# A change to a kernel

A Trainium2 kernel in raw Bass. Each change is traced through the code before it is run; then its result is given, and at the end why.

## The inputs

From the reference program:

~~~python
D_MODEL = 1024
BATCH = 1
SEQ = 512
DEPTH = 2
HEAD_DIM = 64
H_A = D_MODEL // HEAD_DIM
KV_A = 4
G_A = H_A // KV_A
WINDOW_A = 128
BLOCK_A = 128
H_B = D_MODEL // HEAD_DIM
DILATED_GROUPS = ((128, 1), (512, 4), (2048, 16))
N_GROUPS_B = len(DILATED_GROUPS)
BLOCK_B = 64
D_FF = -(-8 * D_MODEL // (3 * 256)) * 256
RMS_EPS = 1e-6
NEG = -1e30
CTX_LEN = 256
GRID_W = 64
F_GROUPS = 4
F_GROUP_DIM = D_MODEL // 16
F_WIDTH = F_GROUPS * F_GROUP_DIM
G_HEADS = 4
G_HEAD_DIM = D_MODEL // 16
G_WIDTH = G_HEADS * G_HEAD_DIM
CHUNK = 128
A_HEADS = 8
A_NOPE = D_MODEL // 16
A_ROPE = D_MODEL // 32
A_V = D_MODEL // 16
A_QK = A_NOPE + A_ROPE
A_WIDTH = A_HEADS * A_V
Q_LORA = D_MODEL // 4
KV_LORA = D_MODEL // 8
MIX_WIDTH = F_WIDTH + G_WIDTH + A_WIDTH
IN_WIDTH = 2 * F_WIDTH + 3 * G_WIDTH + Q_LORA + KV_LORA + A_ROPE + A_WIDTH
ROPE_BASE = 10000.0
EPS = 1e-6
Q_BLOCK = 128
_drawn_inputs = setup_inputs
def setup_inputs(seed=0):
    out = dict(first_inputs(seed))
    for name, value in second_inputs(seed + 1).items():
        if name != "x":
            out[name + "_2"] = value
    return out
def setup_inputs(seed=0):
    import zlib
    import numpy as np
    out = dict(_drawn_inputs(seed))
    spreads = {}
    factors = {'norm_mix': 4.547,
     'sink_a': 4.811,
     'norm_final': 2.728,
     'ctx_2': 8.0,
     'c_ctx_2': 3.093,
     'b_mod_2': 5.935,
     'norm_g_2': 7.586,
     'g_ln_g_2': 8.0,
     'g_bs_2': 8.0,
     'q_a_g_2': 8.0,
     'w_uq_2': 3.103,
     'kv_a_g_2': 8.0,
     'q_norm_g_2': 8.0,
     'k_norm_g_2': 8.0}
    for name, (base, spread) in spreads.items():
        noise = np.random.default_rng([zlib.crc32(name.encode()), seed]).standard_normal(out[name].shape)
        drawn = base * np.exp(spread * noise) if base else spread * noise
        out[name] = __import__('jax').numpy.asarray(drawn.astype(out[name].dtype))
    for name, factor in factors.items():
        out[name] = (out[name] * factor).astype(out[name].dtype)
    return out
~~~

## The kernel

This version passes the check below. Parts that the changes do not touch are left out, as marked.

~~~python
import numpy as np
from concourse import bass, mybir
from concourse.alu_op_type import AluOpType as ALU
F32 = mybir.dt.float32
F32R = mybir.dt.float32r
ACT = mybir.ActivationFunctionType
AX = mybir.AxisListType
P = 128
D_MODEL = 1024
KT = D_MODEL // P
SEQ = 512
TT = SEQ // P
CTX = 256
ALLT = SEQ + CTX
NT = ALLT // P
EPS = 1e-6
HD = 64
D_FF = 2816
FT = D_FF // P
WIN = 128
DIL = 4
MT = 3 * KT
A_HEADS, A_NOPE, A_ROPE, A_V = 8, 64, 32, 64
# ... lines 24 to 29 stand in the diff
    v = lambda i, g: [("bv", g, i, half) for half in range(2)]
    first = []
    for g in range(3):
        first += [("bq", g, 0), ("bk", g, 0)] + v(0, g)
# ... lines 34 to 69 left out
class Core:
    def __init__(self, nc, io, V_):
        self.nc, self.io, self.V_ = nc, io, V_
        self.T, self.V, self.A, self.G, self.S = nc.tensor, nc.vector, nc.scalar, nc.gpsimd, nc.sync
# ... lines 74 to 82 stand in the diff
        self.ones = sb("ones", [P, P])
        self.hint = sb("hint", [P, 3])
        self.vec = sb("vec", [P, io["vec"].shape[1]])
        self.slope = sb("slope", [P, 32])
        self.modsum = sb("modsum", [P, 2, MT, 2])
        self.modv = sb("modv", [P, 2, MT, 2])
        self.amul = sb("amul", [P, 2, KT, 2])
        self.r_tok = sb("r_tok", [P, 3, NT])
        self.rows = sb("rows", [P, SEQ + ALLT])
        self.RB1, self.RB = self.rows[:, 0:SEQ], self.rows[:, SEQ:SEQ + ALLT]
        self.sq = sb("sq", [P, 2, ALLT])
        self.top = self.offset = (nc.sbuf_base + 127) // 256 * 256 + 128
        self.landed = [nc.alloc_semaphore(f"w_landed{i}") for i in range(RING)]
# ... lines 96 to 109 left out
        self.h_high = Count(nc, "h_high")
# ... lines 111 to 113 left out
    def sb(self, name, shape, dt=F32):
        return self.nc.alloc_sbuf_tensor(name, shape, dt)
    def ctx(self, name, shape, dt=F32):
        size = int(np.prod(shape[1:])) * 4
        t = self.nc.alloc_sbuf_tensor_at(name, shape, dt, offset=self.offset)
        self.offset += (size + 31) // 32 * 32
        return t
    def vcol(self, name, i=0):
# ... lines 122 to 131 stand in the diff
    def mm3(self, out, wh, wl, ah, al, start, stop, w_is_lhs=True, shared=False):
        T, skip = self.T, dict(skip_group_check=True) if shared else {}
        if w_is_lhs:
            T.matmul(out, wh, ah, start=start, stop=False)
            T.matmul(out, wh, al, start=False, stop=False)
            return T.matmul(out, wl, ah, start=False, stop=stop)
        T.matmul(out, ah, wh, start=start, stop=False, **skip)
# ... lines 139 to 146 stand in the diff
            if lows is not None:
                self.T.wait_ge(self.h_low.h, lows + k + 1)
            ins = self.mm3(out, wh[:, k, :], wl[:, k, :], h[0][:, k, :], h[1][:, k, :], k == 0, k == KT - 1)
        return ins
# ... lines 151 to 162 left out
def sync_stream(c, mods, da):
    S, w = c.S, c.io["wstream"]
    for n in range(1, NB):
        if n == 8:
# ... lines 167 to 173 stand in the diff
    turns = {y.n0 + 18 + LEAD: y for y in layers}
    at = {o.n0 + o.block[m] + 1 + LEAD: (o, m) for o in outs for m in range(1, KT)}
    for n in range(BY_VECTOR, NB):
        if n == BY_VECTOR:
            G.wait_ge(c.w_low, BY_VECTOR)
        if n in at:
            out, m = at[n]
            out.gpsimd(m)
# ... lines 182 to 188 stand in the diff
    def __init__(self, c, h, e):
        self.c, self.h = c, h
        self.sq0, self.ad0 = c.squared.take(KT), c.sq_added.take(KT - 1)
        self.hh0, self.hl0 = c.h_high.take(KT), c.h_low.take(KT)
        self.roots = TokenRoots(c, e, c.RB[:, 0:SEQ], 2, 5)
    def sync(self):
        c = self.c
        S = c.S
        for i, (k0, k1) in enumerate(X_PIECES):
            S.dma_start(c.x[:, k0:k1, :], c.io["x"][:, k0:k1, :]).then_inc(c.d_x[i], 16)
        S.dma_start(c.ident[:, :], c.io["ident"]).then_inc(c.d_const, 16)
        S.dma_start(c.slope[:, :], c.io["slope"]).then_inc(c.d_const, 16)
# ... lines 201 to 205 left out
    def tensor_sum(self):
        c = self.c
        c.T.wait_ge(c.sq_added.h, self.ad0 + KT - 1)
        self.roots.tensor_sums()
# ... lines 210 to 216 stand in the diff
        V, gain = c.V, c.vcol("norm_mix", 0)
        V.memset(c.ones[:, :], 1.0).then_inc(c.ones_set, 1)
        V.wait_ge(c.d_vec, 16)
        for k in range(KT):
# ... lines 221 to 226 left out
        for k in range(1, KT):
            V.wait_ge(c.squared.h, self.sq0 + k + 1)
            if k >= 2:
                V.wait_ge(c.sq_added.h, self.ad0 + k - 1)
            V.tensor_tensor(c.RB[:, 0:SEQ], c.RB[:, 0:SEQ], c.sq[:, k % 2, 0:SEQ], ALU.add).then_inc(c.sq_added.h, 1)
        self.roots.vector()
    def scalar(self):
# ... lines 234 to 240 stand in the diff
        for i, (k0, k1) in enumerate(X_PIECES):
            A.wait_ge(c.d_x[i], 16)
            for k in range(k0, k1):
                A.activation(h[0][:, k, :], c.x[:, k, :], ACT.Copy, scale=gain[:, k:k + 1]).then_inc(c.h_high.h, 1)
# ... lines 245 to 248 left out
        for k in range(KT):
            if k >= 3:
                A.wait_ge(c.sq_added.h, self.ad0 + k - 2)
            to = c.RB[:, 0:SEQ] if k == 0 else c.sq[:, k % 2, 0:SEQ]
# ... lines 253 to 255 left out
class OutProjection:
    def __init__(self, c, n0, nk, act, act_low, order, h, gain, norder, banks=(0, 1), spare=None, late=False):
        self.c, self.n0, self.nk, self.nb, self.act, self.act_low, self.order = c, n0, nk, nk, act, act_low, order
# ... lines 259 to 271 left out
        if h is not None:
            self.sq0, self.ss0, self.add0 = c.squared.take(KT), c.summed.take(1), c.sq_added.take(KT - 1)
            self.slots = [c.sq[:, :, :].rearrange("p a n -> p (a n)")[:, i * SEQ:(i + 1) * SEQ] for i in range(3)]
# ... lines 275 to 305 left out
    def tensor_close(self):
# ... lines 307 to 309 left out
        c.sum_rows(0, c.RB1[:, :], True, True).then_inc(c.summed.h, 1)
    def gpsimd(self, m):
        c = self.c
        c.G.wait_ge(c.squared.h, self.sq0 + m + 1)
        if m >= 2:
            c.G.wait_ge(c.sq_added.h, self.add0 + m - 1)
        c.G.tensor_tensor(c.RB1[:, :], c.RB1[:, :], self.slots[m % 3], ALU.add).then_inc(c.sq_added.h, 1)
    def vector(self, mods=None, context=None):
        c = self.c
        V = c.V
# ... lines 320 to 351 left out
    def add_squares(self, m):
# ... lines 353 to 356 left out
        c.V.tensor_tensor(c.RB[:, 0:SEQ], c.RB[:, 0:SEQ], c.sq[:, m % 2, 0:SEQ], ALU.add)
        c.V.tensor_tensor(c.RB1[:, :], c.RB1[:, :], self.sqg[m % 2][:, :], ALU.add).then_inc(c.sq_added.h, 1)
# ... lines 359 to 381 left out
    def norm(self, m):
        c, h = self.c, self.h
        A = c.A
        A.wait_ge(c.x_added.h, self.x0 + m + 1)
        if h is not None:
            xin = self.norder(c.x[:, m, :])
            A.activation(h[0][:, m, :], xin, ACT.Copy, scale=self.gain[:, m:m + 1]).then_inc(c.h_high.h, 1)
            if m >= 4:
                A.wait_ge(c.sq_added.h, self.add0 + m - 3)
            A.activation(self.slots[m % 3] if m else c.RB1[:, :], xin, ACT.Square).then_inc(c.squared.h, 1)
        else:
            if m >= 3:
                A.wait_ge(c.sq_added.h, self.add0 + m - 2)
            to = (c.RB[:, 0:SEQ], c.RB1[:, :]) if m == 0 else (c.sq[:, m % 2, 0:SEQ], self.sqg[m % 2][:, :])
            A.activation(to[0], c.x[:, m, :], ACT.Square)
            A.activation(to[1], c.x[:, m, :], ACT.Square, scale=self.gain[:, m:m + 1]).then_inc(c.squared.h, 1)
class FinalNorm:
    def __init__(self, c, out, gain, e):
# ... lines 400 to 403 left out
        self.spread_from = [c.sq[:, i, 0:SEQ].rearrange("p (t n) -> p t n", t=TT) for i in range(2)]
    def tensor_sums(self):
        c = self.c
        c.T.wait_ge(c.sq_added.h, self.add0 + KT - 1)
        for i, src in enumerate((c.RB, c.RB1)):
# ... lines 409 to 426 left out
        V, r = c.V, c.r_tok
# ... lines 428 to 438 left out
        A, r = c.A, c.r_tok
# ... lines 440 to 442 left out
    def scalar_keep_gain(self):
        c, e = self.c, self.e
        c.A.wait_ge(e.gain_spread.h, self.ss0 + 1)
        c.A.activation(c.RB1[:, :], c.ps[:, 6, :], ACT.Copy).then_inc(e.gain_kept.h, 1)
# ... lines 447 to 449 left out
    def vector_update(self, x0):
        c = self.c
        V, RB1 = c.V, c.RB1[:, :]
        V.wait_ge(self.e.gain_kept.h, self.cp0 + 1)
        for k in range(KT):
            V.scalar_tensor_tensor(c.x[:, k, :], c.x[:, k, :], self.gain[:, k:k + 1], RB1, ALU.mult,
                                   ALU.mult).then_inc(c.x_added.h, 1)
class WindowAttention:
    UNITS = 32
# ... lines 459 to 464 stand in the diff
        self.qT = [c.ctx(f"qT{i}", [P, SEQ]) for i in range(2)]
        self.vS = c.ctx("vS", [P, TT, 256])
        self.sinks = c.ctx("sinks", [P, 64])
        self.prob = [c.ctx(f"wprob{i}", [P, 2, 3 * P]) for i in range(2)]
# ... lines 469 to 474 left out
        self.osb = c.ctx("wosb", [P, SEQ])
# ... lines 476 to 482 left out
        self.spread, self.spread_out, self.out_normed = sem("spread"), sem("spread_out"), sem("out_normed")
# ... lines 484 to 497 left out
    def tensor(self, out):
        c = self.c
        T, ps, n0 = c.T, c.ps, self.n0
# ... lines 501 to 521 left out
        for u in range(self.UNITS + 2):
# ... lines 523 to 535 left out
            if u == 28:
                T.wait_ge(self.evacuated, 10)
                T.wait_ge(self.spread_out, 6)
# ... lines 539 to 543 left out
    def slices(self, a, b):
        c = self.c
        for i in range(a, b):
            x, k = i // 8, i % 8
            n = self.n0 + 4 + x
            if k == 0:
                c.T.wait_ge(c.w_low, n + 1)
                c.T.wait_ge(self.evacuated, x + 1)
                for tile in range(8):
                    if self.spread_chunk(tile) == x:
                        c.T.wait_ge(self.spread_out, tile + 1)
# ... lines 555 to 583 left out
    def sum_values(self, u):
        T, tile, (b, lo, nk) = self.c.T, u // 4, self.keys(u)
        T.wait_ge(self.copied, u + 1)
        if b == 0 and tile >= 2:
            T.wait_ge(self.out_normed, tile - 1)
# ... lines 589 to 594 left out
    def spread_out_of(self, tile):
# ... lines 596 to 598 left out
        if tile == 7:
            c.T.wait_ge(self.spread_out, 7)
# ... lines 601 to 613 left out
        V = c.V
# ... lines 615 to 636 left out
    def bias_and_max(self, u):
        c, tile, (b, lo, nk) = self.c, u // 4, self.keys(u)
        V, off = c.V, P * (lo - b + 1)
# ... lines 640 to 644 left out
        for e in range(2):
            V.tensor_tensor_reduce(self.prob[u % 2][:, e, 0:nk * P], c.ps[:, e, 0:nk * P],
                                   self.bias[tile % 2][e][:, off:off + nk * P], -(HD ** -0.5), 3e38, ALU.add, ALU.min,
# ... lines 648 to 660 left out
        V, den = self.c.V, self.den[tile % 2][:, :]
# ... lines 662 to 669 left out
    def norm_out(self, tile):
        V = self.c.V
        V.wait_ge(self.summed_v, 4 * tile + 4)
        V.wait_ge(self.spread_out, tile + 1)
        if tile:
            V.wait_ge(self.out_high, tile)
        V.tensor_tensor(self.osb[:, :], self.c.ps[:, 4 + tile % 2, :], self.RD[:, :], ALU.mult).then_inc(self.out_normed, 1)
    def low_out(self, tile):
        V, cols = self.c.V, slice(tile * SEQ, (tile + 1) * SEQ)
        V.wait_ge(self.out_high, tile + 1)
        V.tensor_tensor(self.al[:, cols], self.osb[:, :], self.ah[:, cols].bitcast(F32), ALU.subtract).then_inc(self.out_low, 1)
    def make_bias(self, tile):
# ... lines 682 to 684 left out
        for e in range(2):
            ins = c.A.activation(self.bias[tile % 2][e][:, :], self.dist[:, :], ACT.Copy,
# ... lines 687 to 689 left out
        A, par, (b, lo, nk) = self.c.A, u // 4 % 2, self.keys(u)
# ... lines 691 to 697 left out
    def scalar(self):
        c, n0 = self.c, self.n0
        A = c.A
        A.dma_start(self.dist[:, :], c.io["dist0"]).then_inc(self.d_tables, 16)
        A.dma_start(self.sinks[:, :], c.io["sinks"]).then_inc(self.d_tables, 16)
# ... lines 703 to 711 left out
        A.activation(c.RB[:, 0:SEQ], c.ps[:, 5, :], ACT.Copy).then_inc(self.r_out, 1)
        A.wait_ge(roots.e.tokens_inverted.h, roots.ti0 + 1)
        A.wait_ge(c.w_used, n0 + 3)
        for t in range(TT):
            ins = A.activation(self.vS[:, t, :], c.flat(0, t * 256, 256), ACT.Copy, scale=c.r_tok[:, 0, t:t + 1])
# ... lines 717 to 719 left out
        for u in range(self.UNITS + 4):
# ... lines 721 to 727 left out
            if u % 4 == 2 and u > 4:
                tile = u // 4 - 1
                A.wait_ge(self.out_normed, tile + 1)
                A.activation(self.ah[:, tile * SEQ:(tile + 1) * SEQ], self.osb[:, :], ACT.Copy).then_inc(self.out_high, 1)
# ... lines 732 to 738 left out
    def copy_spread(self, tile):
        c = self.c
        c.A.wait_ge(self.spread, tile + 1)
        if tile:
            c.A.wait_ge(self.out_normed, tile)
        c.A.activation(self.RD[:, :], c.ps[:, 6 + self.spread_chunk(tile) % 2, :], ACT.Copy).then_inc(self.spread_out, 1)
    def free_banks(self):
        self.c.T.wait_ge(self.biased, 64)
class DilatedAttention:
    NK = 4 * P
    NB = 5 * HD + 2 * P
    UNITS = 32
    def __init__(self, c, n0, h, ah, al, x_done, before):
        self.c, self.n0, self.h, self.ah, self.al, self.x_done, self.before = c, n0, h, ah, al, x_done, before
        self.dist = c.ctx("dist1", [P, self.NB + DIL + P])
        self.bias = c.ctx("bias1", [P, 2, self.NB])
        qT_at = c.offset
# ... lines 756 to 759 left out
        main = c.sq[:, :, 0:self.NK]
        late = c.nc.alloc_sbuf_tensor_at("dprob_late", [P, 2, self.NK], F32, offset=qT_at)[:, :, :]
        self.prob = [late if u > 28 and u % 2 else main for u in range(self.UNITS)]
        self.probT = c.ctx("dprobT", [P, 2, self.NK])
        self.near = [c.ctx(f"dnear{i}", [P, TT, 2, 2]) for i in range(2)]
        self.nm = [c.ctx(f"dnm{i}", [P, DIL, 2]) for i in range(2)]
        self.den = [c.ctx(f"dden{i}", [P, DIL, 2]) for i in range(2)]
        self.masked = c.ctx("dmasked", [P, TT, DIL, 4])
        self.low = c.ctx("dlow", [P, DIL, 2])
# ... lines 769 to 775 stand in the diff
        self.evacuated, self.bias_made = sem("evacuated"), sem("bias_made")
        self.scored, self.biased, self.exped, self.turned = sem("scored"), sem("biased"), sem("exped"), sem("turned")
        self.copied0, self.copied1, self.summed_v = sem("copied0"), sem("copied1"), sem("summed_v")
        self.near_masked, self.exchanged = sem("near_masked"), sem("exchanged")
        self.part_made, self.part_exped = sem("part_made"), sem("part_exped")
        self.inverse, self.spread, self.spread_out = sem("inverse"), sem("spread"), sem("spread_out")
        self.out_read, self.out_normed = sem("out_read"), sem("out_normed")
# ... lines 783 to 785 left out
        blocks = self.first + [b for s in self.steps for b in s]
        self.chunks, self.chunk_at = [], {}
        for i, b in enumerate(blocks):
            if b[0] in ("bq", "bk") or (b[0] == "bv" and b[3] == 0):
                self.chunk_at[b[0:3]] = len(self.chunks)
                self.chunks.append((b[0:3], n0 + i))
# ... lines 792 to 797 stand in the diff
                if b[0:2] == ("bv", 0) and b[3] == 1:
                    self.moved_at[u] = b[2]
    def banks(self, x):
        (what, g, i), _ = self.chunks[x]
        if what == "bv":
# ... lines 803 to 807 left out
    def by_block(ap):
        return ap.rearrange("p (i r) -> p r i", r=DIL)
    @staticmethod
    def by_residue(ap):
        return ap.rearrange("p (r i) -> p r i", r=DIL)
    def dense(self, n, block):
# ... lines 814 to 818 left out
        if block[0] == "bv":
# ... lines 820 to 835 left out
    def tensor(self, out):
        c = self.c
        T, n = c.T, self.n0
        for i, b in enumerate(self.first):
# ... lines 840 to 848 left out
            if b[0:2] == ("bv", 2):
# ... lines 850 to 852 left out
        for u in range(self.UNITS):
# ... lines 854 to 858 left out
            for i, b in enumerate(self.steps[u]):
# ... lines 860 to 885 left out
    def scores(self, u):
# ... lines 887 to 895 left out
        pieces = [(0, at, k0, n) for at, k0, n in near] + [(g, (g + 1) * P, r * P, P) for g in (1, 2)]
        for g, at, k0, n in pieces:
            for e in range(2):
                rows = slice(HD * e, HD * e + HD)
                ins = T.matmul(c.ps[:, e, at:at + n], self.qT[par][g][rows, r * P:(r + 1) * P],
                               self.kT[par][g][rows, k0:k0 + n], start=True, stop=True)
        ins.then_inc(self.scored, 1)
    def turn_probs(self, u):
# ... lines 904 to 907 left out
        if u >= 4:
            T.wait_ge(self.spread_out, 2 * (u // 4))
        cols = (0, P, 2 * P, 3 * P) if r < 3 else (P, 0, 2 * P, 3 * P)
        for e in range(2):
            T.wait_ge(self.exped, 4 * u + 2 * e + 2)
            for k, at in enumerate(cols):
                ins = T.transpose(c.ps[:, 2 + e, k * P:(k + 1) * P], self.prob[u][:, e, at:at + P], c.ident[:, :])
            ins.then_inc(self.turned, 1)
    def sum_values(self, u):
# ... lines 917 to 920 left out
        if r == 0:
            v = max(self.chunk_at[("bv", g, tile // 2)] for g in range(1, 3))
# ... lines 923 to 927 left out
        for i, value in enumerate(values):
# ... lines 929 to 952 left out
    def evacuate(self, x):
        c = self.c
        V, (what, n) = c.V, self.chunks[x]
        kind, g, i = what
        if kind == "bv":
# ... lines 958 to 964 left out
        else:
# ... lines 966 to 968 left out
            if g == 0:
                dst, src, r = self.by_block(dst), self.by_residue(src), self.by_residue(r)
            V.tensor_tensor(dst, src, r, ALU.mult).then_inc(self.evacuated, 1)
    def sync(self, n):
        S = self.c.S
        if n in self.moves:
            i, b = self.moves[n]
            S.wait_ge(self.evacuated, self.chunk_at[("bv", 0, i)] + 1)
            for r in range(DIL):
                S.dma_start(self.vS[i % 2][0][r:P:DIL, b, :],
                            self.vE[i % 2][32 * b:32 * b + 32, r, :]).then_inc(self.d_blocks, 16)
    def edge_values(self, i):
        V, vS, vE = self.c.V, self.vS[i % 2][0], self.vE[i % 2]
# ... lines 982 to 986 left out
    def made_by(self, n):
        return sum(1 for what, m in self.chunks if m + (2 if what[0] == "bv" else 1) <= n)
    def vector(self):
        c = self.c
        V, n, x = c.V, self.n0 + len(self.first), 0
# ... lines 992 to 1033 left out
    def bias_and_max(self, u):
        c, V, r, par = self.c, self.c.V, u % 4, u // 4 % 2
        lo, hi = ((0, 3 * HD), (0, 4 * HD), (0, 4 * HD), (HD, 4 * HD))[r]
        off = HD if r < 3 else -HD
# ... lines 1038 to 1041 left out
        for e in range(2):
            V.tensor_tensor_reduce(self.prob[u][:, e, lo:hi], c.ps[:, e, lo:hi], self.bias[:, e, lo + off:hi + off],
# ... lines 1044 to 1053 left out
        V = self.c.V
# ... lines 1055 to 1063 left out
        V, nm, low, part = self.c.V, self.nm[tile % 2][:, :, :], self.low[:, :, :], self.part
# ... lines 1065 to 1071 left out
        V, par = self.c.V, tile % 2
# ... lines 1073 to 1086 left out
        for a in range(2):
            ins = V.tensor_copy(self.rden[a][:, :, :], part[:, a].rearrange("p r e -> p (r e)").unsqueeze(2).broadcast_to([P, 8, HD]))
        ins.then_inc(self.inverse, 1)
    def norm_out(self, tile):
# ... lines 1091 to 1100 stand in the diff
        V.tensor_tensor(self.al[:, cols], self.osb[:, :], self.ah[:, cols].bitcast(F32), ALU.subtract).then_inc(self.out_low, 1)
    def make_bias(self, tile):
        A = self.c.A
        if tile:
            A.wait_ge(self.biased, 16 * tile)
        for e in range(2):
            ins = A.activation(self.bias[:, e, :], self.dist[:, 0:self.NB], ACT.Copy,
# ... lines 1108 to 1113 left out
    def scalar(self):
        c = self.c
        A = c.A
        A.wait_ge(c.x_added.h, self.x_done)
        A.dma_start(self.dist[:, :], c.io["dist1"]).then_inc(self.d_table, 16)
# ... lines 1119 to 1122 left out
        self.splits(n + RING - 1)
        for u in range(self.UNITS):
            tile, between, blocks = u // 4, u % 4 == 0 and u, len(self.steps[u])
# ... lines 1126 to 1128 left out
            self.splits(n + RING)
            if between:
                self.splits(n + RING + 1)
                self.copy_spread(tile - 1)
            self.splits(n + RING - 1 + max(blocks, 1))
# ... lines 1134 to 1139 left out
            n += blocks
# ... lines 1141 to 1148 left out
        A, r, par = self.c.A, u % 4, u // 4 % 2
# ... lines 1150 to 1158 left out
    def copy_second(self, u):
# ... lines 1160 to 1163 left out
        c.A.activation(self.probT[:, 1, :], c.ps[:, 3, :], ACT.Copy).then_inc(self.copied1, 1)
    def weigh(self, tile):
        A, part = self.c.A, self.part[:, :, :, :]
        A.wait_ge(self.part_made, tile + 1)
        A.activation(part, part, ACT.Exp, scale=-1.0).then_inc(self.part_exped, 1)
# ... lines 1169 to 1175 stand in the diff
        A.activation(self.osb[:, :], ps[:, 2, :], ACT.Copy).then_inc(self.spread_out, 1)
    def high_out(self, tile):
        A = self.c.A
        A.wait_ge(self.out_normed, tile + 1)
        A.activation(self.ah[:, tile * SEQ:(tile + 1) * SEQ], self.osb[:, :], ACT.Copy).then_inc(self.out_high, 1)
class ContextNorm:
# ... lines 1182 to 1191 left out
    def vector(self):
        c = self.c
        V = c.V
        for k in range(1, KT):
# ... lines 1196 to 1198 left out
            V.tensor_tensor(self.rb, self.rb, c.sq[:, k % 2, SEQ:ALLT], ALU.add).then_inc(self.sq_added, 1)
# ... lines 1200 to 1205 left out
        c, y, V = self.c, self.layer, self.c.V
# ... lines 1207 to 1214 left out
        c, y, A = self.c, self.layer, self.c.A
# ... lines 1216 to 1219 left out
    def load(self):
        c = self.c
        c.A.wait_ge(self.mods.done, MOD_ROWS)
        c.A.dma_start(c.y[:, :, :], c.io["ctx"]).then_inc(c.d_y, 16)
    def scalar(self):
        c = self.c
        A = c.A
        A.wait_ge(c.d_y, 16)
        for k in range(KT):
            if k >= 3:
                A.wait_ge(self.sq_added, k - 2)
            A.activation(self.rb if k == 0 else c.sq[:, k % 2, SEQ:ALLT], c.y[:, k, :], ACT.Square).then_inc(self.squared, 1)
# ... lines 1232 to 1234 left out
        c.A.activation(self.rb, c.flat(2, 0, CTX), ACT.Sqrt, bias=EPS, scale=1.0 / D_MODEL).then_inc(self.rooted, 1)
class VectorMods:
    def __init__(self, c, l, name, late_products):
# ... lines 1238 to 1240 left out
        self.products = c.sq[:, :, :].rearrange("p a n -> p (a n)")[:, 0:D_MODEL]
# ... lines 1242 to 1246 left out
    def sync(self):
        self.c.S.dma_start(self.cond, self.c.io["cond"]).then_inc(self.d_cond, 16)
    def load(self, i):
# ... lines 1250 to 1252 left out
        c.A.dma_start(self.rows[:, i % 2, :], c.io["wmod"][MOD_ROWS * self.l + i]).then_inc(self.d_rows[i % 2], 16)
# ... lines 1254 to 1259 left out
        V = c.V
# ... lines 1261 to 1269 left out
class SwiGlu:
    def __init__(self, c, n0, name, h, l, before):
        self.c, self.n0, self.h = c, n0, h
        self.before = before
# ... lines 1274 to 1302 left out
        V, rb = c.V, c.RB[:, 0:SEQ]
# ... lines 1304 to 1319 left out
    def scalar(self):
        c = self.c
        A = c.A
        for j in range(FT):
# ... lines 1324 to 1332 left out
            A.activation(self.mh[:, j * SEQ:(j + 1) * SEQ], self.ur[i][:, :], ACT.Copy).then_inc(self.m_high, 1)
def vector_modulation(c):
    V, vec, V_ = c.V, c.vec, c.V_
# ... lines 1336 to 1351 left out
class Layer:
    def __init__(self, c, l, n0, sems, final):
        self.c, self.l, self.n0, self.final, self.e = c, l, n0, final, sems
        nc = c.nc
        self.both = l == 0
        self.nt = NT if self.both else TT
        self.nq = self.nt * P
        self.pieces = ((0, SEQ), (SEQ, CTX))[:2 if self.both else 1]
# ... lines 1360 to 1366 stand in the diff
            self.hx, self.hy = [a[:, :, 0:SEQ] for a in h], [a[:, :, SEQ:ALLT] for a in h]
        h_end = c.offset
        self.ag = c.ctx(L + "ag", [P, 4, ALLT])
        self.spare = c.offset
# ... lines 1371 to 1373 left out
        stage1 = c.offset
        self.tmp = c.ctx(L + "tmp", [P, 3, ALLT])
        self.sqv = nc.alloc_sbuf_tensor_at(L + "sqv", [P, NT, 4, HD], F32, offset=stage1)
# ... lines 1377 to 1385 left out
        after = c.offset
        c.offset = stage1 + (2 * A_HEADS * ALLT + NT * A_HEADS * A_V) * 4
# ... lines 1388 to 1396 left out
        self.tables_end = c.offset
        c.offset = after
# ... lines 1399 to 1401 left out
        at = lambda name, shape, off, dt=F32: nc.alloc_sbuf_tensor_at(L + name, shape, dt, offset=off)
        self.m_hi = at("m_hi", [P, KT, ALLT], h_end - 2 * KT * ALLT * 4, F32R)
        self.m_lo = at("m_lo", [P, KT, ALLT], h_end - KT * ALLT * 4, F32R)
        ua, ub = h_end - KT * ALLT * 4 - 4 * ALLT * 4, h_end - 4 * ALLT * 4
        self.U = at("U", [P, 2, 2, ALLT], ua)
        self.F_ = at("F", [P, 2, ALLT], ub)
        self.wuq = at("wuq", [P, 2, A_HEADS * A_QK], ub + 2 * ALLT * 4)
        self.wukv = c.rows[:, 0:1024]
        self.work = [at(f"work{i}", [P, A_HEADS, A_QK], (ub, ub + ALLT * 4, ua + 4096)[i]) for i in range(3)]
        c.offset = stage1
# ... lines 1412 to 1414 left out
        stage2 = c.offset
        self.loads2 = [(self.glg[:, :], c.io["glg"][l]), (self.bsb[:, :, :].rearrange("p a n -> p (a n)"), c.io["gbs"][l]),
                       (self.gains[:, :, :].rearrange("p a n -> p (a n)"), c.io["qkg"][l]),
                       (self.gcol[0:A_NOPE, :], c.io["qkgT"][l]),
                       (self.rope[:, :, :, :].rearrange("p a b n -> p (a b n)"), c.io["rope"])]
        self.loads = [(self.dft[a][:, :], c.io["dft"][:, a]) for a in range(2)]
        self.loads += [(self.dfd[:, :], c.io["dfd"]),
                       (self.wfm[:, :, :].rearrange("p a n -> p (a n)"), c.io["wfmix"][l]),
                       (self.wsT[:, :, :].rearrange("p a n -> p (a n)"), c.io["gws"][l])]
        if self.both:
            self.loads += [(self.dfc[a][:, :], c.io["dfc"][:, a]) for a in range(2)]
# ... lines 1426 to 1454 left out
        self.wsq = [c.sq[:, i, :] for i in range(2)]
        c.offset = stage2
# ... lines 1457 to 1461 left out
        c.offset = self.top
# ... lines 1463 to 1480 left out
        V = c.V
# ... lines 1482 to 1492 left out
        c, e, V = self.c, self.e, self.c.V
# ... lines 1494 to 1508 left out
        c, n0 = self.c, self.n0
# ... lines 1510 to 1535 left out
    def tensor_in(self):
        c, e, n0 = self.c, self.e, self.n0
        T, ps = c.T, c.ps
# ... lines 1539 to 1560 left out
        for lo, nn, h in ((0, SEQ, self.hx), (SEQ, CTX, self.hy)):
            for k in range(KT):
# ... lines 1563 to 1565 left out
                ins = c.mm3(c.flat(6, lo, nn)[0:A_ROPE], c.w_hi[:, n % RING, ks], c.w_lo[:, n % RING, ks],
                            h[0][:, k, :], h[1][:, k, :], k == 0, k == KT - 1)
        ins.then_inc(c.w_used, 1)
        for i, (what, kk) in enumerate(ROWS):
# ... lines 1570 to 1589 left out
            if i == 0:
                T.wait_ge(e.rope_out.h, self.kr0 + 1)
                krT = c.sq[0:A_ROPE, 1, :]
# ... lines 1593 to 1609 left out
    def token_sums(self, i):
# ... lines 1611 to 1615 left out
        for t in range(tiles):
            ins = T.matmul(c.ps[:, bank, t:t + 1], c.sq[:, i % 2, t * P:(t + 1) * P], c.ones[:, 0:1],
                           start=i in (0, 2) and t == 0, stop=i in (1, 2) and t == tiles - 1, skip_group_check=True)
        ins.then_inc(c.summed.h, 1)
    def scalar_in(self):
        c, e, n0 = self.c, self.e, self.n0
        A = c.A
# ... lines 1623 to 1625 left out
        for t in range(self.nt):
            A.wait_ge(c.w_used, n0 + 4)
            A.activation(self.tm[:, t, :], c.ps[:, t, :], ACT.Copy).then_inc(e.tok_out.h, 1)
        c.split_high(n0 + 4 + LEAD)
        A.wait_ge(c.w_used, n0 + 5)
        A.activation(c.sq[0:A_ROPE, 1, :], c.flat(6, 0, ALLT)[0:A_ROPE], ACT.Copy).then_inc(e.rope_out.h, 1)
        for i, (what, kk) in enumerate(ROWS):
# ... lines 1633 to 1638 left out
            if i == 0:
                A.wait_ge(e.rope_turned.h, self.krt0 + 1)
                A.activation(self.kro[:, :, :].rearrange("p t d -> p (t d)"), c.ps[:, 0, 0:NT * A_ROPE],
                             ACT.Copy).then_inc(e.rope_in.h, 1)
# ... lines 1643 to 1648 left out
            if what in ("cq", "ckv"):
# ... lines 1650 to 1652 left out
                A.activation(dst, src, ACT.Copy, scale=c.vec[:, g:g + 1])
# ... lines 1654 to 1657 left out
                A.activation(c.sq[:, kk % 2, 0:width], src, ACT.Square).then_inc(c.squared.h, 1)
# ... lines 1659 to 1662 left out
    def vector_in(self):
        c, e, n0, nt = self.c, self.e, self.n0, self.nt
        V, st, ng = c.V, self.st, self.nt * 4
        gv = self.tm[:, 0:nt, 256:512].rearrange("p t (h d) -> p t h d", h=4)
        groups = lambda ap: ap.rearrange("p (t h) -> p t h", h=4)
        per_head = lambda row, t: st[:, row, 4 * t:4 * t + 4].unsqueeze(2).broadcast_to([P, 4, HD])
        V.wait_ge(e.tok_out.h, self.tok0 + nt)
        V.tensor_reduce(groups(st[:, 0, 0:ng]), gv, AX.X, ALU.add)
# ... lines 1671 to 1679 left out
        V.tensor_reduce(groups(st[:, 1, 0:ng]), self.sqv[:, 0:nt], AX.X, ALU.add).then_inc(e.gate_summed.h, 1)
# ... lines 1681 to 1694 left out
        V, tm, fold = self.c.V, self.tm, self.fold
# ... lines 1696 to 1705 left out
        V, st, ng, gains, gcol = c.V, self.st, self.nt * 4, self.gains, self.gcol
# ... lines 1707 to 1729 left out
    def tensor_mix(self):
# ... lines 1731 to 1758 left out
        for ft in range(2):
            for k in range(2):
                for i, (lo, nn) in enumerate(self.pieces):
# ... lines 1762 to 1786 left out
        V = c.V
# ... lines 1788 to 1825 left out
    def scalar_mix(self):
        c, e, nq = self.c, self.e, self.nq
        A = c.A
        A.wait_ge(e.gu_out.h, self.gu0 + 2)
        A.wait_ge(c.w_used, self.n0 + 18)
        A.dma_start(self.wukv, c.io["wukv"][self.l]).then_inc(self.e.d_ukv.h, 16)
        A.dma_start(self.wuq[:, :, :].rearrange("p a n -> p (a n)"), c.io["wuq"][self.l]).then_inc(self.e.d_uq.h, 16)
        c.load_table(ACT.Sqrt)
        for ft in range(2):
            for a in range(2):
                A.wait_ge(e.fourier_done.h, self.ft0 + 2 * ft + a + 1)
                A.activation(self.U[:, a, ft, 0:nq], c.flat((0, 2)[a], 0, nq), ACT.Copy).then_inc(e.u_out.h, 1)
            if ft == 0:
                for pr in range(2):
                    A.wait_ge(e.mix_gated.h, self.mg0 + pr + 1)
                    A.activation(self.m_hi[:, 2 + pr, 0:nq], self.mixed(pr), ACT.Copy).then_inc(e.m_high.h, 1)
        for ft in range(2):
            for i, (lo, nn) in enumerate(self.pieces):
                A.wait_ge(e.f_done.h, self.fd0 + len(self.pieces) * ft + i + 1)
                A.activation(self.F_[:, ft, lo:lo + nn], c.flat((4, 6)[ft], lo, nn), ACT.Copy).then_inc(e.f_out.h, 1)
# ... lines 1846 to 1851 left out
    def high_mix(self, ft):
        c, e, nq = self.c, self.e, self.nq
        c.A.wait_ge(e.fmix_gated.h, self.fg0 + ft + 1)
        c.A.activation(self.m_hi[:, ft, 0:nq], self.fg[:, ft, 0:nq], ACT.Copy).then_inc(e.m_high.h, 1)
    def vector_tokens(self):
        c, e = self.c, self.e
        V = c.V
# ... lines 1859 to 1884 left out
        c, ps = self.c, self.c.ps
# ... lines 1886 to 1944 left out
    def values_out(self, i):
        c, t = self.c, self.jobs[i][1]
        c.A.activation(self.vS[:, t, :], c.ps[:, self.job_bank(i) + 1, :], ACT.Copy,
                       scale=c.r_tok[:, 2, t:t + 1]).then_inc(self.e.v_out.h, 1)
    def scalar_heads(self):
        c, e = self.c, self.e
        A = c.A
# ... lines 1952 to 1956 left out
        for i in range(2, self.nj + 2):
# ... lines 1958 to 1969 left out
            A.activation(dst[:, :, t * P:(t + 1) * P], src, ACT.Copy,
# ... lines 1971 to 1982 left out
        V, sm = c.V, self.small[:, i % 2, :]
# ... lines 1984 to 1994 left out
        V, (what, t) = c.V, self.jobs[i]
# ... lines 1996 to 2017 left out
    def gpsimd_heads(self):
        c, e, G = self.c, self.e, self.c.G
        for i, (what, t) in enumerate(self.jobs):
            if what == "k" or t >= TT:
                continue
            G.wait_ge(e.evacuated.h, self.ev0 + i + 1)
            G.drain()
# ... lines 2025 to 2028 left out
            for q in range(2):
                a0, b0 = 8 * q, 8 * (1 - q)
                G.tensor_tensor(rt4[:, :, :, a0:a0 + 8], wr4[:, :, :, b0:b0 + 8],
                                tab[:, :, a0:a0 + 8].unsqueeze(1).broadcast_to([P, A_HEADS, 2, 8]), ALU.mult)
            G.drain()
            G.tensor_tensor(wr, wr, self.rtab[:, 0, 0, t, :].unsqueeze(1).broadcast_to([P, A_HEADS, A_ROPE]), ALU.mult)
            G.drain()
            G.tensor_tensor(wr, wr, self.rtmp[:, :, :], ALU.add).then_inc(e.turned_q.h, 1)
# ... lines 2037 to 2062 left out
    def out_piece(self, u, bank, lo, nn, at=0, k0=0, k1=KT):
        c, b = self.c, (self.n0 + 18 + u) % RING
        for k in range(k0, k1):
            if u == 0 and lo == 0 and k == 4:
                c.T.wait_ge(self.e.out_low.h, self.joint.lo0 + self.nt)
            ins = c.mm3(c.flat(bank, at, nn), c.w_hi[:, b, k * P:(k + 1) * P], c.w_lo[:, b, k * P:(k + 1) * P],
# ... lines 2069 to 2072 left out
        V, late = c.V, KT // 2 if self.both else KT
# ... lines 2074 to 2089 left out
    def add_squares(self, m):
# ... lines 2091 to 2094 left out
        c.V.tensor_tensor(c.RB[:, 0:w], c.RB[:, 0:w], c.sq[:, m % 2, 0:w], ALU.add).then_inc(c.sq_added.h, 1)
    def vector_out_context(self):
        c, e, V, late = self.c, self.e, self.c.V, KT // 2
# ... lines 2098 to 2100 left out
        for i in range(late):
            V.wait_ge(e.y_squared, i + 1)
            V.tensor_tensor(c.RB[:, SEQ:ALLT], c.RB[:, SEQ:ALLT], c.sq[:, i % 2, SEQ:ALLT], ALU.add).then_inc(e.y_sq_added, 1)
            V.drain()
    def scalar_out(self):
        c, n = self.c, self.n0 + 18
        A, late = c.A, KT // 2 if self.both else KT
        for u in range(KT):
# ... lines 2109 to 2112 left out
            if self.both:
# ... lines 2114 to 2116 left out
                to = c.RB if u == 0 else c.sq[:, u % 2, :]
# ... lines 2118 to 2121 left out
    def scalar_out_context(self):
        c, e, A, late = self.c, self.e, self.c.A, KT // 2
        for u in range(late, KT):
# ... lines 2125 to 2127 left out
            A.activation(c.sq[:, u % 2, SEQ:ALLT], c.y[:, u, :], ACT.Square).then_inc(e.y_squared, 1)
# ... lines 2129 to 2149 left out
class TokenRoots:
    def __init__(self, c, e, src, bank, out):
# ... lines 2152 to 2154 left out
        self.r, self.spread_from = c.r_tok[:, 0, 0:self.tiles], c.RB1[:, 0:self.tiles * P]
# ... lines 2156 to 2182 left out
        self.h_scaled, self.tok_out, self.folded = count("h_scaled"), count("tok_out"), count("tokens_folded")
# ... lines 2184 to 2205 left out
class Joint:
    def __init__(self, layer):
        self.y, self.c, self.e = layer, layer.c, layer.e
        c, e, spare = self.c, self.e, layer.spare
        L, top = f"j{layer.l}_", c.offset
        at = lambda name, off: c.nc.alloc_sbuf_tensor_at(L + name, [P, ALLT], F32, offset=off)[:, :]
        self.both, self.blocks = layer.both, layer.nt
# ... lines 2213 to 2220 left out
        for i, (b, hd, heads) in enumerate(self.units):
# ... lines 2222 to 2226 left out
        self.last = {b: i for i, (b, hd, heads) in enumerate(self.units)}
        self.first = {}
        for i, (b, hd, heads) in enumerate(self.units):
            self.first.setdefault(b, i)
        self.spreads = {}
        for b in range(self.blocks):
# ... lines 2233 to 2235 left out
            free = [i for i, u in enumerate(self.units) if u[2] == 2 and i >= self.last[b] + 3 and i not in self.spreads]
# ... lines 2237 to 2246 left out
        self.prob = [at(f"prob{i}", spare + i * ALLT * 4) for i in range(3)]
        self.probT = [c.ctx(L + "probT0", [P, ALLT])[:, :], c.sq[:, 0, :], c.sq[:, 1, :]]
        self.rden = c.ctx(L + "rden", [P, A_HEADS, A_V])
        c.offset = layer.tables_end
        self.nm = c.ctx(L + "nm", [P, 2 * A_HEADS])
        self.den = c.ctx(L + "den", [P, self.blocks, A_HEADS])
        self.gt = [c.RB1[:, :].rearrange("p (f n) -> p f n", f=4),
                   c.RB[:, 0:512].rearrange("p (f n) -> p f n", f=4)]
        c.offset = top
        self.sc0, self.mx0, self.ex0 = e.scored.take(n), e.maxed.take(n), e.exped.take(self.exps[-1])
        self.tr0, self.cp0, self.pv0 = e.turned.take(n), e.copied.take(n), e.summed_v.take(self.sums[-1])
        self.in0, self.sp0, self.ga0 = e.inverse.take(self.blocks), e.spread.take(self.blocks), e.gated.take(self.blocks)
        self.no0, self.hi0, self.lo0 = e.normed.take(self.blocks), e.out_high.take(self.blocks), e.out_low.take(self.blocks)
# ... lines 2260 to 2268 left out
    def gated_before(self, i):
        b = self.units[i][0]
        return sorted(self.last[x] for x in range(self.blocks)).index(self.last[b])
    def nth(self, b):
        return sorted(range(self.blocks), key=lambda x: self.last[x]).index(b) + 1
# ... lines 2274 to 2316 left out
    def sum_values(self, i):
# ... lines 2318 to 2321 left out
        if pair == 0:
            done = [x for x in range(self.blocks) if self.kind(x) == self.kind(b) and x < b]
            if done:
                T.wait_ge(e.gated.h, self.ga0 + self.nth(done[-1]))
        for k in range(n):
            for s in range(2):
                if heads == 2:
                    moving = self.probT[i % 3][:, s * CTX + k * P:s * CTX + (k + 1) * P]
                else:
                    moving = self.probT[(i - 1 + s) % 3][:, k * P:(k + 1) * P]
                t, head = (TT + k if heads == 2 else k), 2 * pair + s
                ins = T.matmul(c.ps[A_V * s:A_V * s + A_V, 6 + self.kind(b), pair * P:(pair + 1) * P],
                               self.y.vS[:, t, head * A_V:(head + 1) * A_V], moving, start=k == 0, stop=k == n - 1)
# ... lines 2335 to 2360 left out
    def max(self, i):
        c, e = self.c, self.e
        b, hd, heads = self.units[i]
        at = hd + A_HEADS * self.kind(b)
# ... lines 2365 to 2368 left out
        c.V.tensor_reduce(self.nm[:, at:at + heads], scores, AX.X, ALU.max, negate=True).then_inc(e.maxed.h, 1)
# ... lines 2370 to 2379 left out
        c, e, V, x = self.c, self.e, self.c.V, self.kind(b)
        before = [o for o in self.order if self.kind(o) == x and self.order.index(o) < self.order.index(b)]
# ... lines 2382 to 2388 left out
        V, den, place = c.V, self.den[:, b, :], self.order.index(b)
# ... lines 2390 to 2396 left out
        c, e, V, gt = self.c, self.e, self.c.V, self.gt[self.kind(b)]
# ... lines 2398 to 2411 left out
    def exp(self, i):
# ... lines 2413 to 2418 left out
        for s in range(heads):
            at = hd + s + A_HEADS * self.kind(b)
            c.A.activation(self.prob[i % 3][:, s * n:(s + 1) * n], c.flat(2 * (i % 2), s * n, n), ACT.Exp,
                           bias=self.nm[:, at:at + 1], accum_out=self.den[:, b, hd + s:hd + s + 1]).then_inc(e.exped.h, 1)
    def high_out(self, b):
        c, e, y = self.c, self.e, self.y
        c.A.wait_ge(e.normed.h, self.no0 + self.order.index(b) + 1)
        c.A.activation(y.m_hi[:, 4:8, self.cols(b)], self.gt[self.kind(b)], ACT.Copy).then_inc(e.out_high.h, 1)
def build(nc, io, V_):
    c = Core(nc, io, V_)
    T, S = c.T, c.S
# ... lines 2430 to 2432 left out
    body = c.offset
# ... lines 2434 to 2438 left out
    c.offset = body
# ... lines 2440 to 2443 left out
    c.offset = body
# ... lines 2445 to 2449 left out
    c.offset = body
# ... lines 2451 to 2455 left out
    c.offset = c.top
# ... lines 2457 to 2463 left out
    for k in range(KT):
        S.wait_ge(c.x_added.h, c.x_added.n - KT + k + 1)
        S.dma_start(io["out"][:, k, :], c.x[:, k, :]).then_inc(c.d_out, 16)
    S.wait_ge(c.d_out, 16 * KT)
# ... lines 2468 to 2537 left out
def lay_out(x):
# ... lines 2539 to 2552 left out
    blocks = []
    for kind, *w in PLAN:
# ... lines 2555 to 2573 left out
        elif kind == "bv":
# ... lines 2575 to 2585 left out
        blocks.append(b)
    arr = {"wstream": np.stack(blocks), "wmod": np.stack([g["w_mod_2"][l][:, t * P:(t + 1) * P].T for l in range(2) for t in range(MOD_ROWS)]),
# ... lines 2588 to 2614 left out
    arr.update(shape_constants())
    return arr, V_
def kernel(**inputs):
# ... lines 2618 to 2621 left out
    io = {n: nc.dram_tensor("in_" + n, a.shape, F32, kind="ExternalInput").ap() for n, a in arr.items()}
    io["out"] = nc.dram_tensor("out", (P, KT, SEQ), F32, kind="ExternalOutput").ap()
    build(nc, io, V_)
# ... lines 2625 to 2627 left out
~~~

## The check

Each version is built for the chip and then run in the instruction-level simulator with its race detector on. The run must end, and the outputs must be finite and agree with the reference within bounds. A version can fail by a data race, a semaphore race, a deadlock, NaN or inf, wrong values, a read of memory that it has not written, or a refusal by the build. The simulator fills memory that was never written with NaN and refuses most reads of bytes that still belong to an earlier tile. The race detector takes semaphore waits and drains, with what follows from them, as order. Queue order serves between TensorE's matmuls and transposes, except in the row-tile case below; on another engine it does not order a compute instruction's write after an earlier compute instruction's read, whatever the distance. It also counts as data races, when nothing orders them, two engines on one PSUM bank and 32-partition quadrant, reads included; two matmuls from different row tiles of one tiling mode into one bank and quadrant; and two Pool instructions in which different Q7 cores both read or both write the same 16 partitions, the cores being counted from each operand's start partition. A wait on an engine's compute instruction covers its earlier compute instructions. Most reads of SBUF or PSUM bytes last written under another tensor's name are refused, padding included.

## Change 1, to the kernel above

~~~diff
--- before.py
+++ after.py
@@ -24,6 +24,7 @@
 A_QK = A_NOPE + A_ROPE
 BIG = 1e32
 RING = 4
+SLOT, SHIFT = 1088, 48
 LEAD = 3
 def dilated_order():
     qk = lambda j: [(w, g, j) for g in range(3) for w in ("bq", "bk")]
@@ -74,9 +75,10 @@
         sb = self.sb
         self.ps = nc.alloc_psum_tensor("ps", [P, 8, 512], F32)
         off = (nc.sbuf_base + 31) // 32 * 32
-        self.w_lo = nc.alloc_sbuf_tensor("w_lo", [P, RING, 1024], F32R)
-        self.w_raw = nc.alloc_sbuf_tensor_at("w_raw", [P, RING, 1024], F32, offset=off)
-        self.w_hi = sb("w_hi", [P, RING, 1024], F32R)
+        self.w_lo = nc.alloc_sbuf_tensor("w_lo", [P, RING, SLOT], F32R)
+        self.w_raw = nc.alloc_sbuf_tensor_at("w_raw", [P, RING, SLOT], F32, offset=off)
+        self.w_hi = sb("w_hi", [P, RING, SLOT], F32R)
+        self.moving = set()
         self.x = sb("x", [P, KT, SEQ])
         self.y = sb("y", [P, KT, CTX])
         self.ident = sb("ident", [P, P])
@@ -122,10 +124,13 @@
         return self.vec[:, self.V_[name] + i * KT:self.V_[name] + (i + 1) * KT]
     def flat(self, bank, start, n):
         return self.ps[:, :, :].rearrange("p b n -> p (b n)")[:, bank * 512 + start:bank * 512 + start + n]
+    def slot(self, ring, n):
+        at = SHIFT if n in self.moving else 0
+        return ring[:, n % RING, at:at + 1024]
     def split_high(self, n):
         if n < NB:
             self.A.wait_ge(self.landed[n % RING], 16 * (n // RING + 1))
-            self.A.activation(self.w_hi[:, n % RING, :], self.w_raw[:, n % RING, :],
+            self.A.activation(self.slot(self.w_hi, n), self.slot(self.w_raw, n),
                               ACT.Copy).then_inc(self.w_high, 1)
     def load_table(self, function, col=0):
         self.A.activation(self.hint[:, col:col + 1], self.ones[:, 0:1], function)
@@ -139,8 +144,8 @@
         T.matmul(out, ah, wl, start=False, stop=False, **skip)
         return T.matmul(out, al, wh, start=False, stop=stop, **skip)
     def weights(self, n, groups):
-        return (self.w_hi[:, n % RING, :].rearrange("p (k m) -> p k m", k=groups),
-                self.w_lo[:, n % RING, :].rearrange("p (k m) -> p k m", k=groups))
+        return (self.slot(self.w_hi, n).rearrange("p (k m) -> p k m", k=groups),
+                self.slot(self.w_lo, n).rearrange("p (k m) -> p k m", k=groups))
     def feat_chunk(self, n, out, h, ks, lows=None):
         wh, wl = self.weights(n, KT)
         for k in ks:
@@ -167,7 +172,7 @@
             mods.sync()
         if n >= RING:
             S.wait_ge(c.w_used, n + 1 - RING)
-        S.dma_start(c.w_raw[:, n % RING, :], w[n]).then_inc(c.landed[n % RING], 16)
+        S.dma_start(c.slot(c.w_raw, n), w[n]).then_inc(c.landed[n % RING], 16)
         da.sync(n)
 def gpsimd_stream(c, outs, layers):
     G = c.G
@@ -182,7 +187,7 @@
         if n in turns:
             turns[n].gpsimd_heads()
         G.wait_ge(c.w_high, n + 1)
-        G.tensor_tensor(c.w_lo[:, n % RING, :], c.w_raw[:, n % RING, :], c.w_hi[:, n % RING, :].bitcast(F32),
+        G.tensor_tensor(c.slot(c.w_lo, n), c.slot(c.w_raw, n), c.slot(c.w_hi, n).bitcast(F32),
                         ALU.subtract).then_inc(c.w_low, 1)
 class Begin:
     WARM = 18
@@ -210,7 +215,7 @@
     def low_block(self, n):
         c = self.c
         c.V.wait_ge(c.w_high, n + 1)
-        c.V.tensor_tensor(c.w_lo[:, n % RING, :], c.w_raw[:, n % RING, :], c.w_hi[:, n % RING, :].bitcast(F32),
+        c.V.tensor_tensor(c.slot(c.w_lo, n), c.slot(c.w_raw, n), c.slot(c.w_hi, n).bitcast(F32),
                           ALU.subtract).then_inc(c.w_low, 1)
     def vector(self):
         c, h = self.c, self.h
@@ -234,7 +239,7 @@
         c, h = self.c, self.h
         A, gain = c.A, c.vcol("norm_mix", 0)
         A.dma_start(c.vec[:, :], c.io["vec"]).then_inc(c.d_vec, 16)
-        A.dma_start(c.w_raw[:, 0, :], c.io["wstream"][0]).then_inc(c.landed[0], 16)
+        A.dma_start(c.slot(c.w_raw, 0), c.io["wstream"][0]).then_inc(c.landed[0], 16)
         A.wait_ge(c.ones_set, 1)
         c.load_table(ACT.Copy, 1)
         A.wait_ge(c.d_vec, 16)
@@ -459,6 +464,7 @@
     DONE = [min(64, (5 * (u + 1) + 1) // 2 if u < 16 else 40 + 2 * (u - 15)) for u in range(UNITS)]
     def __init__(self, c, n0, h, ah, al, begin):
         self.c, self.n0, self.h, self.ah, self.al, self.begin = c, n0, h, ah, al, begin
+        c.moving.update((n0 + 1, n0 + 2))
         self.dist = c.ctx("dist0", [P, 3 * P])
         self.bias = [[c.ctx(f"bias0_{i}{e}", [P, 3 * P]) for e in range(2)] for i in range(2)]
         self.kT = [c.ctx(f"kT{m}", [P, SEQ]) for m in range(2)]
@@ -769,7 +775,7 @@
         self.part = c.ctx("dpart", [P, 2, DIL, 2])
         self.wden = c.ctx("dwden", [P, 2, DIL, 2])
         self.rden = [c.ctx(f"drden{i}", [P, 8, HD]) for i in range(2)]
-        self.osb, self.fac = c.RB1, c.ctx("dfac", [P, SEQ])
+        self.osb, self.fac = c.RB1, c.sq[:, :, self.NK:ALLT]
         sem = lambda what: c.nc.alloc_semaphore("da_" + what)
         self.r_turned, self.r_out, self.d_table = sem("r_turned"), sem("r_out"), sem("d_table")
         self.d_blocks, self.edged = sem("d_blocks"), sem("edged")
@@ -792,6 +798,7 @@
         self.moves = {n0 + i + RING + 1 + t: (b[2], t) for i, b in enumerate(blocks)
                       if b[0:2] == ("bv", 0) and b[3] == 1 for t in range(TT)}
         self.nb = len(blocks)
+        c.moving.update(n0 + i for i, b in enumerate(blocks) if b[0] == "bv")
         self.moved_at = {}
         for u, s in enumerate(self.steps):
             for b in s:
@@ -1091,10 +1098,12 @@
         V, ps = self.c.V, self.c.ps
         V.wait_ge(self.summed_v, 4 * tile + 4)
         V.wait_ge(self.spread_out, 2 * tile + 2)
-        V.tensor_tensor(self.by_residue(self.fac[:, :]), self.by_block(ps[:, 4, :]), self.by_residue(self.fac[:, :]), ALU.mult)
+        fac = self.fac.rearrange("p a (r i) -> p a r i", r=2)
+        V.tensor_tensor(fac, ps[:, 4, :].rearrange("p (i a r) -> p a r i", a=2, r=2), fac, ALU.mult)
         V.tensor_tensor(self.osb[:, :], ps[:, 5, :], self.osb[:, :], ALU.mult).then_inc(self.out_read, 1)
         V.drain()
-        V.tensor_tensor(self.osb[:, :], self.osb[:, :], self.fac[:, :], ALU.add).then_inc(self.out_normed, 1)
+        osb = self.osb[:, :].rearrange("p (a n) -> p a n", a=2)
+        V.tensor_tensor(osb, osb, self.fac, ALU.add).then_inc(self.out_normed, 1)
     def low_out(self, tile):
         V, cols = self.c.V, slice(tile * SEQ, (tile + 1) * SEQ)
         V.wait_ge(self.out_high, tile + 1)
@@ -1169,7 +1178,7 @@
     def copy_spread(self, tile):
         A, ps = self.c.A, self.c.ps
         A.wait_ge(self.spread, 2 * tile + 1)
-        A.activation(self.fac[:, :], ps[:, 3, :], ACT.Copy).then_inc(self.spread_out, 1)
+        A.activation(self.fac, ps[:, 3, :].rearrange("p (a n) -> p a n", a=2), ACT.Copy).then_inc(self.spread_out, 1)
         A.wait_ge(self.spread, 2 * tile + 2)
         if tile:
             A.wait_ge(self.out_low, tile)
@@ -1360,7 +1369,9 @@
         L = f"l{l}_"
         self.top = c.offset
         if self.both:
+            c.offset += 192
             self.hy = [c.ctx(L + "hy" + what, [P, KT, CTX], F32R) for what in ("_hi", "_lo")]
+            c.offset += 64
             self.hx = [c.ctx(L + "hx" + what, [P, KT, SEQ], F32R) for what in ("_hi", "_lo")]
         else:
             h = [c.ctx(L + "h" + what, [P, KT, ALLT], F32R) for what in ("_hi", "_lo")]
~~~

### Trace

1. Hunks in order.
   - `SLOT, SHIFT = 1088, 48`: ring constants.
   - Core: `w_lo`, `w_raw`, `w_hi` get 1088-element slots, and there is a `moving` set.
   - `slot()`: picks columns 0:1024 or 48:1072; `split_high` uses it.
   - `weights`, `sync_stream`, `gpsimd_stream`, `low_block` and the first DMA go through `slot`.
   - WindowAttention marks n0+1 and n0+2 as moving. DilatedAttention marks every `bv` block.
   - `fac` moves from its own 2048 bytes to `c.sq[:, :, 512:768]`. `norm_out` and `copy_spread` are re-viewed as [P, 2, 256].
   - Layer 0 skips 192 bytes before `hy` and 64 bytes before `hx`.

2. Does every ring access agree on the shift? DMA, high split, low subtraction and `weights` all ask `slot` with the same n. A shifted block fills 48:1072 of 1088, inside its slot. Two printed readers index directly: `c.w_hi[:, n % RING, ks]` in `tensor_in` and `c.w_hi[:, b, k * P:(k + 1) * P]` in `out_piece`. Both are Layer blocks, which no constructor puts in `moving`, so the shift there is 0. The readers in WindowAttention and `dense` are mostly left out.

3. Could the `w_raw`/`w_lo` alias go wrong? Both start at the same base and have the same shape, so block n covers identical bytes in each. The `w_lo` write replaces exactly the bytes written as `w_raw`. A reuse of the slot at another shift waits `c.w_used, n + 1 - RING`. The 192-byte start is a multiple of 4, so it is legal for fp32.

4. Is `moving` full before use? It is filled by constructors, and instructions are emitted by later methods. The order inside `build` is left out; the `c.offset = body` resets before the streams fit constructors coming first.

5. Does the new `fac` view compute the same thing? Old: `fac[r*128+i] *= ps4[4*i+r]`, r in 0..3. New: position a*256+r*128+i is multiplied by ps4[4*i+2*a+r]. With residue 2a+r these are equal. For a=1, r=0, i=5: position 261, PSUM column 22; the old form with residue 2 gives 261 and 22. The final add splits `osb` as (a n), matching. Three free dimensions are used already by `gpsimd_heads`' `rt4`. One input is in PSUM and one in SBUF, which VectorE permits.

6. Do `fac`'s new bytes collide? `main = c.sq[:, :, 0:self.NK]` stops at column 512 and `fac` starts there. Earlier users include the preceding projection's `slots`, which span all 1536 elements of `sq`. `copy_spread(0)` waits on `spread`, raised by TensorE. TensorE's own wait on the last `sq_added` sits in left-out lines of `tensor_close`, but `prob` overwrites the same slots already. The next projection's `norm` waits `x_added` from VectorE, which follows `norm_out`. ContextNorm also writes `c.sq[:, k % 2, SEQ:ALLT]`, the very bytes of `fac`. Its root reads bank 2 (`c.flat(2, 0, CTX)`), which dilated attention occupies with `turn_probs`, so it appears to run outside that phase; its call site is left out.

7. Space: the rings grow 2 x 4 x 64 x 4 = 2048 bytes, and `fac` returns 2048 in the dilated phase. Layer 0 grows by 2304 in all. The totals cannot be formed from the printed lines.

8. Layer 0 addresses, relative to `top`. `hy_hi` starts at 192 and `hy_lo` ends at 16576. `hx` starts at 16640 and `h_end` is 49408. `m_hi = h_end - 49152` is therefore at 256, where it was at 0; `m_lo` is at 24832, where it was at 24576. U, F, `wuq` and `work` also hang on `h_end`, and keep their distance to `hx`. Within layer 0, `hy` moves only 64 bytes down against them, so no new pair of buffers overlaps there.

9. What of layer 1? It takes the else branch: `h = [c.ctx(L + "h" + what, [P, KT, ALLT], F32R)...]` with no shift. With `c.offset = self.top` restored by layer 0, layer 1's `h_hi` starts at 0 and `h_lo` at 24576 if it is built on the same base. Formerly layer 1's `h_hi[:, k, :]` lay exactly on layer 0's `m_hi[:, k, :]`: x columns on x columns, context on context.

10. Does anything rest on that match? Printed facts:
   - `late = KT // 2 if self.both else KT` in `vector_out` and `scalar_out`, plus separate `vector_out_context` and `scalar_out_context` for `range(late, KT)`.
   - So context output for u = 4..7 is finished separately, after x's.
   - Four late blocks equal `RING = 4`, so their weights can stay in the ring.
   - Only the second layer uses joint [KT, ALLT] storage sliced into `hx` and `hy`, the same shape as `m_hi`.

   This arrangement lets layer 1's `hx` be written while TensorE still reads `m_hi[:, :, SEQ:ALLT]` for late context pieces.

11. Overlap now, in bytes. `m_hi[:, 0, SEQ:ALLT]` is 256+2048 = 2304 to 3328. Layer 1's `hx_hi[:, 1, :]` is 3072 to 5120. They share 3072..3328, which is 64 columns. For k=3: context 11520..12544 against `hx_hi[:, 4, :]` from 12288, again 256 bytes. For k=7: 23808..24832 against `h_lo[:, 0, 0:64]` at 24576. Before, k=0 gave 2048..3072, disjoint from 3072. The low halves shift likewise.

12. Does a wait close it? The x side is ordered by `x_added`, which says x pieces are done. Late context pieces come after those on TensorE and are not covered by it. The Trainium skill says engines run in parallel and are ordered only by semaphores. The lines that write layer 1's `hx` are left out, so a wait on the late context cannot be excluded.

13. Weighing: the ring and `fac` rewrites trace correctly. The one new overlap is layer 1's x activations on layer 0's context columns of `m_hi`/`m_lo`, caused by the 256-byte move, and no printed wait covers it. The forecast is a data race there, with moderate confidence because the writing and waiting lines are not printed.

Verdict before the run: it fails with a data race (chance of passing: 42 in 100).

### Result

The version failed with a data race.

~~~text
RaceCondition: Single-core race (core 0)
WRITE(l1_h_hi_178) without proper synchronization with prior op READ(l0_m_hi_160) which is PE instruction #9545, but this WRITE is only synchronized with PE instructions through #9542.
Prior Instruction I-12951 :  PE Matmult out=[dt.float32@ps_set+2560:[[4096, 128], [1, 256]]] in=[dt.float32r@l0_m_hi_160_set+512:[[6144, 128], [1, 256]], dt.float32r@w_lo_set:[[4352, 128], [1, 128]]] start_tensor_calc=False stop_tensor_calc=False tile_size=(128, 128) tile_position=(0, 0) 
Current Instruction I-19730 : ACT Activation wait:S[h_scaled]>=18 out=[dt.float32r@l1_h_hi_178_set+768:[[6144, 128], [1, 512]]] in=[dt.float32@l1_tmp_184_set+768:[[2304, 128], [1, 512]], dt.float32@modv_set+50:[[96, 128], [1, 1]], 1, 0] func=ActivationFunctionType.Identity  update:S[h_high]++1
~~~

## Trying a fix

Step 11 found it. `m_hi` +512 with 256 columns is context k=0, bytes 2304 to 3328; layer 1's `h_hi` +768 with 512 columns is `hx` k=1, from 3072. PE #9545 reads, the ACT write is synchronized through #9542, and the two 256-byte layer 0 gaps shifted only `m_hi`.

~~~diff
--- before.py
+++ after.py
@@ -1375,4 +1375,5 @@
             self.hx = [c.ctx(L + "hx" + what, [P, KT, SEQ], F32R) for what in ("_hi", "_lo")]
         else:
+            c.offset += 256
             h = [c.ctx(L + "h" + what, [P, KT, ALLT], F32R) for what in ("_hi", "_lo")]
             self.hx, self.hy = [a[:, :, 0:SEQ] for a in h], [a[:, :, SEQ:ALLT] for a in h]
~~~

Layer 1's `h_hi` now starts at 256 and `h_lo` at 24832, exactly where layer 0 has `m_hi` and `m_lo`, so x columns meet only x columns again. `h_end` is 49408 in both layers, which also restores the match of everything placed after it. The risks are 256 more bytes in layer 1, whose total cannot be formed, and a second fault in the ring or the `fac` move that this race hid. Passing is likely. Chance of passing: 84 in 100.

The patched version passed the check.

The run confirms that layer 1 fits and is ordered when its `h` starts 256 bytes higher (not run on a chip). It cures the overlap: no order is added, all of the change stays, and layer 1's reach grows by 256 bytes. "the two 256-byte layer 0 gaps shifted only `m_hi`" is false: they are 192 and 64 bytes, and move `m_lo` too. That both layers share a base rests on left-out lines.

## Why change 1 failed

In the earlier passing kernel the equal alignment of the two layers' arrays, not a wait, protected the context columns that TensorE still read. The deciding rule comes from the message and the code: when two engines use overlapping bytes and one of them writes, the accesses need order. The Trainium skill says the same of the chip in its overview: unsynced access to the same memory is a real hazard. A chip could therefore feed layer 1's values into layer 0's context product, depending on timing (not run).

The trace in hindsight. Steps 8, 9, 11 and 12 decided it, and they hold on the point that mattered: one layer's arrays moved and the next layer's did not.

Step 10 lists `range(late, KT)` for both context methods, but of the printed lines only `scalar_out_context` has it; the loop printed in `vector_out_context` is `range(late)`.

Step 13 speaks of "The one new overlap", which is false: at the base it assumes, layer 1's first `hy` columns, from byte 2048, also came to lie on layer 0's x columns of `m_hi`, which end at 2304, and so on for each k.

Steps 9, 10 and 12 rested on left-out lines: the base of layer 1, the emission order and the missing wait. The message settles the wait and fits the assumed base. Step 12's remark about `x_added` stays unshown, since the instruction itself waits `h_scaled`. The doubts of steps 2, 4, 6 and 7 about unprinted readers, constructor order, ContextNorm and space are settled for this check, since the patched version keeps the ring shift and the new `fac` and passes.

To carry over. When padding shifts one layer's buffers, recompute the byte ranges of every moved buffer, those placed back from the moved end included, against the next layer's buffers. Two arrays with equal row pitch may be safe only because their columns coincide, with no wait for the columns that never met.
